# Small parameter vectors loaded as contiguous rows and transposed on the tensor engine, with the remaining parameter loads moved later

A Trainium2 kernel in raw Bass, reviewed for correctness before it was run.

## The reference

~~~python
import math, functools
import jax, jax.numpy as jnp
from jax import lax
import numpy as np
D_MODEL = 1024
BATCH = 1
SEQ = 1024
DEPTH = 1
DEC_BATCH = 8
DEC_SEQ = 1
PAST_LEN = 512
PAGE_SIZE = 128
N_META = 16
N_HEADS = 16
N_KV_HEADS = 4
HEAD_DIM = 64
ATTN_WIDTH = N_HEADS * HEAD_DIM
IDX_HEADS = 4
IDX_DIM = 64
TOP_K_MAX = 256
Q_BLOCK = 128
D_INNER = 2 * D_MODEL
SSD_HEAD_DIM = 64
SSD_HEADS = D_INNER // SSD_HEAD_DIM
SSD_GROUPS = 4
HEADS_PER_GROUP = SSD_HEADS // SSD_GROUPS
D_STATE = 128
CONV_W = 4
CONV_DIM = D_INNER + 2 * SSD_GROUPS * D_STATE
CHUNK = 128
D_FF = ((8 * D_MODEL // 3 + 127) // 128) * 128
EPS = 1e-6
IN_SPLITS = (ATTN_WIDTH, N_KV_HEADS * HEAD_DIM, N_KV_HEADS * HEAD_DIM, IDX_HEADS * IDX_DIM, IDX_DIM, IDX_HEADS,
             D_INNER, CONV_DIM, SSD_HEADS, D_MODEL, D_MODEL)
IN_COLS = sum(IN_SPLITS)
kernel_name = "hybrid_dsa_ssd_macaron_step"
def rmsnorm(x, g):
    xf = x.astype(jnp.float32)
    y = xf * lax.rsqrt(jnp.mean(xf * xf, axis=-1, keepdims=True) + EPS)
    return (y * g.astype(jnp.float32)).astype(x.dtype)
def swiglu(x, g, w_gate, w_up, w_down):
    h = rmsnorm(x, g)
    return (jax.nn.silu(h @ w_gate) * (h @ w_up)) @ w_down
def index_scores(qi, ki, wi, qpos, kpos):
    dots = jnp.einsum('bqhd,bsd->bqhs', qi, ki).astype(jnp.float32) * IDX_DIM ** -0.5
    score = jnp.einsum('bqh,bqhs->bqs', wi.astype(jnp.float32) * IDX_HEADS ** -0.5, jax.nn.relu(dots))
    return jnp.where(kpos[None, None, :] <= qpos[None, :, None], score, -jnp.inf)
def sparse_attend(q, ks, vs, valid):
    b, nq = q.shape[:2]
    qg = q.reshape(b, nq, N_KV_HEADS, N_HEADS // N_KV_HEADS, HEAD_DIM)
    s = jnp.einsum('bqhgd,bqnhd->bqhgn', qg, ks).astype(jnp.float32) * HEAD_DIM ** -0.5
    s = jnp.where(valid[:, :, None, None, :], s, -jnp.inf)
    p = jax.nn.softmax(s, axis=-1).astype(vs.dtype)
    o = jnp.einsum('bqhgn,bqnhd->bqhgd', p, vs)
    return o.reshape(b, nq, ATTN_WIDTH)
def dsa_prompt(q, k, v, qi, ki, wi):
    b, L = q.shape[:2]
    k_top = min(TOP_K_MAX, L // 4)
    n_blk = -(-L // Q_BLOCK)
    pad = n_blk * Q_BLOCK - L
    def blocks(a):
        a = jnp.pad(a, [(0, 0), (0, pad)] + [(0, 0)] * (a.ndim - 2))
        return jnp.moveaxis(a.reshape((b, n_blk, Q_BLOCK) + a.shape[2:]), 1, 0)
    kpos = jnp.arange(L)
    bidx = jnp.arange(b)[:, None, None]
    def one_block(args):
        qb, qib, wib, start = args
        qpos = start + jnp.arange(Q_BLOCK)
        _, idx = lax.top_k(index_scores(qib, ki, wib, qpos, kpos), k_top)
        valid = idx <= qpos[None, :, None]
        return sparse_attend(qb, k[bidx, idx], v[bidx, idx], valid)
    starts = jnp.arange(n_blk) * Q_BLOCK
    out = lax.map(one_block, (blocks(q), blocks(qi), blocks(wi), starts))
    return jnp.moveaxis(out, 0, 1).reshape(b, n_blk * Q_BLOCK, ATTN_WIDTH)[:, :L]
def dsa_sample(q, k, v, qi, ki, wi, cache_k, cache_v, cache_ki, page_table):
    b, T = q.shape[:2]
    P = page_table.shape[1] * PAGE_SIZE
    S = P + T
    k_top = min(TOP_K_MAX, S // 4)
    ki_all = jnp.concatenate([cache_ki[page_table].reshape(b, P, IDX_DIM), ki.astype(cache_ki.dtype)], axis=1)
    qpos = P + jnp.arange(T)
    _, idx = lax.top_k(index_scores(qi, ki_all, wi, qpos, jnp.arange(S)), k_top)
    valid = idx <= qpos[None, :, None]
    bidx = jnp.arange(b)[:, None, None]
    pidx = jnp.minimum(idx, P - 1)
    phys = page_table[bidx, pidx // PAGE_SIZE]
    off = pidx % PAGE_SIZE
    nidx = jnp.clip(idx - P, 0, T - 1)
    from_past = (idx < P)[..., None, None]
    ks = jnp.where(from_past, cache_k[phys, off], k[bidx, nidx])
    vs = jnp.where(from_past, cache_v[phys, off], v[bidx, nidx])
    return sparse_attend(q, ks, vs, valid)
def causal_conv(xbc, prev, w, bias):
    T = xbc.shape[1]
    xp = jnp.concatenate([prev.astype(xbc.dtype), xbc], axis=1)
    out = bias
    for j in range(CONV_W):
        out = out + xp[:, j:j + T] * w[j]
    return jax.nn.silu(out), xp[:, xp.shape[1] - (CONV_W - 1):]
def ssd_scan(x, dt, A, Bm, Cm, h0, chunk):
    b, T, G, E, P = x.shape
    N = Bm.shape[-1]
    nc = T // chunk
    f32 = jnp.float32
    x = x.astype(f32).reshape(b, nc, chunk, G, E, P)
    dt = dt.reshape(b, nc, chunk, G, E)
    Bm = Bm.astype(f32).reshape(b, nc, chunk, G, N)
    Cm = Cm.astype(f32).reshape(b, nc, chunk, G, N)
    acs = jnp.cumsum(dt * A, axis=2)
    causal = jnp.tril(jnp.ones((chunk, chunk), bool))
    seg = acs[:, :, :, None] - acs[:, :, None, :]
    Lmat = jnp.exp(jnp.where(causal[:, :, None, None], seg, -jnp.inf))
    CB = jnp.einsum('bzign,bzjgn->bzijg', Cm, Bm)
    M = CB[..., None] * Lmat * dt[:, :, None]
    y_diag = jnp.einsum('bzijge,bzjgep->bzigep', M, x)
    xw = x * (jnp.exp(acs[:, :, -1:] - acs) * dt)[..., None]
    states = jnp.einsum('bzjgn,bzjgep->bzgepn', Bm, xw)
    chunk_decay = jnp.exp(acs[:, :, -1])
    def step(h, inp):
        s, d = inp
        return h * d[..., None, None] + s, h
    h_last, h_prev = lax.scan(step, h0.astype(f32), (jnp.moveaxis(states, 1, 0), jnp.moveaxis(chunk_decay, 1, 0)))
    h_prev = jnp.moveaxis(h_prev, 0, 1)
    y_off = jnp.einsum('bzign,bzgepn->bzigep', Cm, h_prev) * jnp.exp(acs)[..., None]
    return (y_diag + y_off).reshape(b, T, G, E, P), h_last
def ssd_mixer(xbc, dt_raw, z, h0, dt_bias, a_log, d_skip, g_norm, pad_front, chunk):
    b, T = xbc.shape[:2]
    f32 = jnp.float32
    xs, Bm, Cm = jnp.split(xbc, [D_INNER, D_INNER + SSD_GROUPS * D_STATE], axis=-1)
    xs = xs.astype(f32).reshape(b, T, SSD_GROUPS, HEADS_PER_GROUP, SSD_HEAD_DIM)
    Bm = Bm.reshape(b, T, SSD_GROUPS, D_STATE)
    Cm = Cm.reshape(b, T, SSD_GROUPS, D_STATE)
    dt = jax.nn.softplus(dt_raw.astype(f32) + dt_bias.astype(f32)).reshape(b, T, SSD_GROUPS, HEADS_PER_GROUP)
    A = -jnp.exp(a_log.astype(f32)).reshape(SSD_GROUPS, HEADS_PER_GROUP)
    pad_back = (-(pad_front + T)) % chunk
    def padt(a):
        return jnp.pad(a, [(0, 0), (pad_front, pad_back)] + [(0, 0)] * (a.ndim - 2))
    h0g = h0.reshape(b, SSD_GROUPS, HEADS_PER_GROUP, SSD_HEAD_DIM, D_STATE)
    y, h_last = ssd_scan(padt(xs), padt(dt), A, padt(Bm), padt(Cm), h0g, chunk)
    y = y[:, pad_front:pad_front + T] + d_skip.astype(f32).reshape(SSD_GROUPS, HEADS_PER_GROUP)[:, :, None] * xs
    y = y.reshape(b, T, D_INNER) * jax.nn.silu(z.astype(f32))
    yg = y.reshape(b, T, SSD_GROUPS, D_INNER // SSD_GROUPS)
    yg = yg * lax.rsqrt(jnp.mean(yg * yg, axis=-1, keepdims=True) + EPS)
    y = yg.reshape(b, T, D_INNER) * g_norm.astype(f32)
    return y.astype(xbc.dtype), h_last.reshape(b, SSD_HEADS, SSD_HEAD_DIM, D_STATE).astype(h0.dtype)
def layer_forward(x, attend, conv_prev, h0, pad_front, chunk,
                  g_ffn1, w_ffn1_gate, w_ffn1_up, w_ffn1_down, g_mix, w_in, g_q, g_k,
                  conv_w, conv_b, dt_bias, a_log, d_skip, g_ssd_norm,
                  w_attn_out, w_ssd_out, w_o, g_ffn2, w_ffn2_gate, w_ffn2_up, w_ffn2_down):
    x = x + 0.5 * swiglu(x, g_ffn1, w_ffn1_gate, w_ffn1_up, w_ffn1_down)
    h = rmsnorm(x, g_mix)
    b, T = h.shape[:2]
    offsets = np.cumsum(IN_SPLITS)[:-1].tolist()
    q, k, v, qi, ki, wi, z, xbc, dt_raw, ga, gs = jnp.split(h @ w_in, offsets, axis=-1)
    q = rmsnorm(q.reshape(b, T, N_HEADS, HEAD_DIM), g_q)
    k = rmsnorm(k.reshape(b, T, N_KV_HEADS, HEAD_DIM), g_k)
    v = v.reshape(b, T, N_KV_HEADS, HEAD_DIM)
    qi = qi.reshape(b, T, IDX_HEADS, IDX_DIM)
    attn = attend(q, k, v, qi, ki, wi)
    xbc, conv_state = causal_conv(xbc, conv_prev, conv_w, conv_b)
    ssd, ssm_state = ssd_mixer(xbc, dt_raw, z, h0, dt_bias, a_log, d_skip, g_ssd_norm, pad_front, chunk)
    mixed = jax.nn.sigmoid(ga) * (attn @ w_attn_out) + jax.nn.sigmoid(gs) * (ssd @ w_ssd_out)
    x = x + mixed @ w_o
    x = x + 0.5 * swiglu(x, g_ffn2, w_ffn2_gate, w_ffn2_up, w_ffn2_down)
    return x, k, v, ki, ssm_state, conv_state
def setup_inputs(seed: int = 0) -> dict:
    key = jax.random.key(seed)
    keys = iter(jax.random.split(key, 40))
    def nrm(shape, scale=1.0):
        return scale * jax.random.normal(next(keys), shape, jnp.float32)
    def gain(shape):
        return 1.0 + nrm(shape, 0.05)
    n_pages = PAST_LEN // PAGE_SIZE
    n_used = DEC_BATCH * n_pages
    n_pool = n_used + (n_used + 3) // 4
    page_table = jax.random.permutation(next(keys), n_pool)[:n_used].reshape(DEC_BATCH, n_pages).astype(jnp.int32)
    dt0 = jnp.exp(jax.random.uniform(next(keys), (DEPTH, SSD_HEADS), jnp.float32, math.log(1e-3), math.log(1e-1)))
    dt_bias = dt0 + jnp.log(-jnp.expm1(-dt0))
    a_log = jnp.log(jax.random.uniform(next(keys), (DEPTH, SSD_HEADS), jnp.float32, 1.0, 16.0))
    return {
        "x_prompt": nrm((BATCH, SEQ, D_MODEL)),
        "x_sample": nrm((DEC_BATCH, DEC_SEQ, D_MODEL)),
        "cache_k": nrm((DEPTH, n_pool, PAGE_SIZE, N_KV_HEADS, HEAD_DIM)),
        "cache_v": nrm((DEPTH, n_pool, PAGE_SIZE, N_KV_HEADS, HEAD_DIM)),
        "cache_kidx": nrm((DEPTH, n_pool, PAGE_SIZE, IDX_DIM)),
        "state_ssm": nrm((DEPTH, DEC_BATCH, SSD_HEADS, SSD_HEAD_DIM, D_STATE), 0.1),
        "state_conv": nrm((DEPTH, DEC_BATCH, CONV_W - 1, CONV_DIM)),
        "page_table": page_table,
        "meta_tokens": nrm((N_META, D_MODEL)),
        "g_ffn1": gain((DEPTH, D_MODEL)),
        "w_ffn1_gate": nrm((DEPTH, D_MODEL, D_FF), D_MODEL ** -0.5),
        "w_ffn1_up": nrm((DEPTH, D_MODEL, D_FF), D_MODEL ** -0.5),
        "w_ffn1_down": nrm((DEPTH, D_FF, D_MODEL), D_FF ** -0.5),
        "g_mix": gain((DEPTH, D_MODEL)),
        "w_in": nrm((DEPTH, D_MODEL, IN_COLS), D_MODEL ** -0.5),
        "g_q": gain((DEPTH, HEAD_DIM)),
        "g_k": gain((DEPTH, HEAD_DIM)),
        "conv_w": nrm((DEPTH, CONV_W, CONV_DIM), CONV_W ** -0.5),
        "conv_b": nrm((DEPTH, CONV_DIM), 0.02),
        "dt_bias": dt_bias,
        "a_log": a_log,
        "d_skip": gain((DEPTH, SSD_HEADS)),
        "g_ssd_norm": gain((DEPTH, D_INNER)),
        "w_attn_out": nrm((DEPTH, ATTN_WIDTH, D_MODEL), ATTN_WIDTH ** -0.5),
        "w_ssd_out": nrm((DEPTH, D_INNER, D_MODEL), D_INNER ** -0.5),
        "w_o": nrm((DEPTH, D_MODEL, D_MODEL), D_MODEL ** -0.5),
        "g_ffn2": gain((DEPTH, D_MODEL)),
        "w_ffn2_gate": nrm((DEPTH, D_MODEL, D_FF), D_MODEL ** -0.5),
        "w_ffn2_up": nrm((DEPTH, D_MODEL, D_FF), D_MODEL ** -0.5),
        "w_ffn2_down": nrm((DEPTH, D_FF, D_MODEL), D_FF ** -0.5),
    }
def reference(x_prompt, x_sample, cache_k, cache_v, cache_kidx, state_ssm, state_conv, page_table,
              meta_tokens, g_ffn1, w_ffn1_gate, w_ffn1_up, w_ffn1_down, g_mix, w_in, g_q, g_k,
              conv_w, conv_b, dt_bias, a_log, d_skip, g_ssd_norm, w_attn_out, w_ssd_out, w_o,
              g_ffn2, w_ffn2_gate, w_ffn2_up, w_ffn2_down):
    b = x_prompt.shape[0]
    xp = jnp.concatenate([jnp.broadcast_to(meta_tokens[None].astype(x_prompt.dtype), (b, N_META, D_MODEL)), x_prompt], axis=1)
    xs = x_sample
    kp, vp, kip, hp, cp = [], [], [], [], []
    ks, vs, kis, hs, cs = [], [], [], [], []
    for l in range(DEPTH):
        lw = (g_ffn1[l], w_ffn1_gate[l], w_ffn1_up[l], w_ffn1_down[l], g_mix[l], w_in[l], g_q[l], g_k[l],
              conv_w[l], conv_b[l], dt_bias[l], a_log[l], d_skip[l], g_ssd_norm[l],
              w_attn_out[l], w_ssd_out[l], w_o[l], g_ffn2[l], w_ffn2_gate[l], w_ffn2_up[l], w_ffn2_down[l])
        xp, k1, v1, ki1, h1, c1 = layer_forward(
            xp, dsa_prompt, jnp.zeros((b, CONV_W - 1, CONV_DIM), xp.dtype),
            jnp.zeros((b, SSD_HEADS, SSD_HEAD_DIM, D_STATE), xp.dtype), (-N_META) % CHUNK, CHUNK, *lw)
        kp.append(k1); vp.append(v1); kip.append(ki1); hp.append(h1); cp.append(c1)
        attend_s = functools.partial(dsa_sample, cache_k=cache_k[l], cache_v=cache_v[l],
                                     cache_ki=cache_kidx[l], page_table=page_table)
        xs, k2, v2, ki2, h2, c2 = layer_forward(
            xs, attend_s, state_conv[l], state_ssm[l], 0, min(CHUNK, xs.shape[1]), *lw)
        ks.append(k2); vs.append(v2); kis.append(ki2); hs.append(h2); cs.append(c2)
    y_prompt = xp[:, N_META:]
    y_sample = xs
    return (y_prompt, y_sample,
            jnp.stack(kp), jnp.stack(vp), jnp.stack(kip), jnp.stack(hp), jnp.stack(cp),
            jnp.stack(ks), jnp.stack(vs), jnp.stack(kis), jnp.stack(hs), jnp.stack(cs))
_drawn_inputs = setup_inputs
def setup_inputs(seed=0):
    import zlib
    import numpy as np
    out = dict(_drawn_inputs(seed))
    spreads = {}
    factors = {'g_q': 8.0, 'd_skip': 5.453, 'g_ffn2': 3.16}
    for name, (base, spread) in spreads.items():
        noise = np.random.default_rng([zlib.crc32(name.encode()), seed]).standard_normal(out[name].shape)
        drawn = base * np.exp(spread * noise) if base else spread * noise
        out[name] = __import__('jax').numpy.asarray(drawn.astype(out[name].dtype))
    for name, factor in factors.items():
        out[name] = (out[name] * factor).astype(out[name].dtype)
    return out
~~~

## The kernel before

This version passed the check below.

Parts that the change does not touch are left out, as marked.

~~~python
import functools
from contextlib import ExitStack
import concourse.bass as bass
from concourse import mybir
ALU = mybir.AluOpType
ACT = mybir.ActivationFunctionType
F32 = mybir.dt.float32
F32R = mybir.dt.float32r
BF16 = mybir.dt.bfloat16
I32 = mybir.dt.int32
U32 = mybir.dt.uint32
AX_X = mybir.AxisListType.X
P = 128
D = 1024
KD = D // P
META, SEQ, NS = 16, 1024, 8
L = META + SEQ
T = L + NS
NT = (L + P - 1) // P
LAST = L - (NT - 1) * P
CH = [(0, 352), (352, 352), (704, T - 704)]
HD, NH, NKV = 64, 16, 4
TOPK = min(256, L // 4)
PAGES, PS = 4, 128
PAST = PAGES * PS
TOPK_S = min(256, (PAST + 1) // 4)
DI, DSTATE, SH, SG = 2048, 128, 32, 4
CONVD = DI + 2 * SG * DSTATE
DFF = 2816
NF = DFF // P
EPS = 1e-6
MASKED = -1e30
TAKEN = -3e38
COL = dict(q=0, k=1024, v=1280, qi=1536, kiwi=1792, z=1860, xbc=3908, dt=6980, ga=7012, gs=8036)
FFN_TILES = 3 * NF
N_IN = 16 + 16 + 8 + 8 + 24
TILE_FFN1 = 0
TILE_IN = FFN_TILES
TILE_AO = TILE_IN + N_IN
TILE_SO = TILE_AO + 8
TILE_WO = TILE_SO + 16
TILE_FFN2 = TILE_WO + 8
ORD_FFN1 = 0
ORD_IN = NF
ORD_AO = ORD_IN + N_IN // 2
ORD_SO = ORD_AO + 4
ORD_WO = ORD_SO + 8
# ... lines 48 to 60 left out
def build(nc, A, O):
    ctx = ExitStack()
    with ctx:
        ctx.enter_context(nc.allow_non_contiguous_dma(reason="small parameter vectors"))
        def sem(name):
            return ctx.enter_context(nc.semaphore(name))
        BASE = 16512
# ... lines 68 to 82 left out
        XB = KD * T * 4
        r = Region(BASE, 229344 - BASE)
        hhi = r.take("hhi", [P, KD, T], F32R)
        hlo = r.take("hlo", [P, KD, T], F32R)
        R1 = r.cur
        X = r.take("X", [P, KD, T])
        wraw = r.take("wraw", [P, 2, 1024])
        WHI = r.cur
        whi = r.take("whi", [P, 2, 1024], F32R)
        wlo = r.take("wlo", [P, 2, 1024], F32R)
        ident = r.take("ident", [P, P])
        ones = r.take("ones", [P, P])
        blk = r.take("blk", [P, P])
# ... lines 96 to 98 left out
        rep = r.take("rep", [NS, P])
        g1 = r.take("g1", [P, KD])
        gm = r.take("gm", [P, KD])
        g2 = r.take("g2", [P, KD])
        gq = r.take("gq", [P, 1])
        gk = r.take("gk", [P, 1])
        cw = r.take("cw", [P, CONVD // P, 4])
        cb = r.take("cb", [P, CONVD // P])
        gssd = r.take("gssd", [P, DI // P])
        dsk = r.take("dsk", [P, DI // P])
        eps = r.take("eps", [P, 1])
        dtb = r.take("dtb", [SH, 1])
# ... lines 111 to 118 left out
        AR = r.cur
        AEND = r.end
        XIN = AR + 30976
        sq = at("sq", [P, KD, T], F32, BASE)
        hf = at("hf", [P, KD, T], F32, BASE + XB)
        a = Region(XIN + NT * D * 4, AEND - XIN - NT * D * 4)
        rt = a.take("rt", [P, 3, 352])
# ... lines 126 to 133 left out
        xin = Region(XIN, AEND - XIN).take("xin", [P, NT, D])
        qT = at("qT", [P, KD, T], F32, R1)
        a = Region(AR, AEND - AR)
        kT = a.take("kT", [P, 2, T])
# ... lines 138 to 141 left out
        WID = [min(P * (t + 1), L) for t in range(NT)]
        MOFF = [sum(WID[:t]) for t in range(NT)]
# ... lines 144 to 146 left out
        TREG = a.cur
# ... lines 148 to 156 left out
        XR = 1052
# ... lines 158 to 160 left out
        SCR = max(a2.cur, a.cur)
        a = Region(SCR, AEND - SCR)
        SOFF = {t: sum(WID[2:t]) for t in range(2, NT)}
# ... lines 164 to 167 left out
        nrs = a.take("nrs", [P, 352])
        rtail = at("rtail", [P, CONVD // P, 24], F32, dtT_off)
        top8 = at("top8", [P, 8], F32, AEND - 64)
        held = at("held", [P, 1], F32, AEND - 96)
        a = Region(TREG, AEND - TREG)
        SMP = a.cur
# ... lines 174 to 179 left out
        KOUT = BASE + 32768
# ... lines 181 to 187 left out
        NB = CONVD // P
        NXB = DI // P
# ... lines 190 to 196 left out
        HALFB = NS * PAGES // 2
        a = Region(BASE, 2 * XB)
        k2hi = a.take("k2hi", [P, NKV, L], F32R)
        k2lo = a.take("k2lo", [P, NKV, L], F32R)
        qs = a.take("qs", [P, 2, 2, KD, P], F32R)
        kgA_off = a.cur
        kgA = a.take("kgA", [P, HALFB, 256])
        kgB = at("kgB", [P, HALFB, 256], F32, R1 + XB)
        vg = at("vg", [P, NS * PAGES, 256], F32, BASE)
        a = Region(SMP, kidxg_off - SMP)
# ... lines 207 to 210 left out
        SW = PAST + 8
# ... lines 212 to 220 left out
        TF = 3 * SH
# ... lines 222 to 226 left out
        NCH = 1 + SEQ // P
        ttok = at("ttok", [P, NCH, TF], F32, ki2_off)
        xD = nc.dram_tensor("xD", (D, T), F32).ap()
        zD = nc.dram_tensor("zD", (DI, T), F32).ap()
        gaD = nc.dram_tensor("gaD", (D, T), F32).ap()
        gsD = nc.dram_tensor("gsD", (D, T), F32).ap()
        xcD = nc.dram_tensor("xcD", (CONVD, T), F32).ap()
        acsD = nc.dram_tensor("acsD", (SH, T), F32).ap()
        tokD = nc.dram_tensor("tokD", (L, TF), F32).ap()
        sD = nc.dram_tensor("sD", (DI, T), F32).ap()
        smD = nc.dram_tensor("smD", (2, SH, NS), F32).ap()
        bcD = nc.dram_tensor("bcD", (NS, 2 * SG * DSTATE), F32).ap()
        vnD = O["v_sample"]
        setA = ctx.enter_context(nc.psum_tensor("setA", [P, 3, 512], F32))
        setB = ctx.enter_context(nc.psum_tensor("setB", [P, 3, 512], F32))
        bankC = ctx.enter_context(nc.psum_tensor("bankC", [P, 512], F32))
        bankD = ctx.enter_context(nc.psum_tensor("bankD", [P, 512], F32))
        SETS = [setA, setB]
        CD = [bankC, bankD]
        const_ready = sem("const_ready")
        pool_seq = sem("pool_seq")
        dve_seq = sem("dve_seq")
        params_loaded, g1_loaded = sem("params_loaded"), sem("g1_loaded")
        x_loaded = [sem(f"x_loaded{i}") for i in range(3)]
        xT_done = sem("xT_done")
# ... lines 252 to 268 left out
        N_OUT = [0]
        def store(eng, dst, src):
            N_OUT[0] += 1
            return eng.dma_start(dst, src).then_inc(outs_done, 16)
        def trow(t):
            return t * P, (P if t < NT - 1 else LAST), (P if t < NT - 1 else LAST + NS)
        def col_tile(w, c0):
            return w[:, bass.ds(c0, P)].rearrange("(k p) n -> p k n", p=P)
        def dst_cols(slot, tile=None):
            return (wraw if tile is None else tile)[:, slot, :].rearrange("p (k n) -> p k n", k=KD)
        def load_tile(sp, n, half, slot, src, first=False):
            if not first:
                sp.wait_ge(w_split, n - 1)
            dst = dst_cols(slot) if len(src.shape) == 3 else wraw[:, slot, :]
            sp.dma_start(dst, src).then_inc(raw_loaded[slot], 16)
        def split_tile(pool, n, half, slot, used=None, hi=None, lo=None):
            hi, lo = (whi, wlo) if hi is None else (hi, lo)
# ... lines 286 to 297 left out
        def gemm_tile(pe, n, q, slot, ready=None, free=True, between=None):
            pe.wait_ge(w_split, n + 1)
            for c, (o, w) in enumerate(CH):
                if ready is not None:
                    pe.wait_ge(ready[0], ready[1] + c + 1)
# ... lines 303 to 305 left out
                    mm = products(pe, SETS[slot][:, c, 0:w], whi[:, slot, bass.ts(k, P)],
                                  wlo[:, slot, bass.ts(k, P)], hhi[:, k, o:o + w], hlo[:, k, o:o + w],
                                  k == 0, k == KD - 1)
                mm.then_inc(gemm_done[slot], 1)
                if between is not None:
                    between(c)
        def gemm_pair(pe, n, q, ready, between=None):
            pe.wait_ge(w_split, n + 2)
            for c, (o, w) in enumerate(CH):
                if ready is not None:
                    pe.wait_ge(ready[0], ready[1] + c + 1)
                for j in range(2):
                    if q:
                        pe.wait_ge(gemm_evac[j], 3 * (q - 1) + c + 1)
                    for k in range(KD):
                        mm = products(pe, SETS[j][:, c, 0:w], whi[:, j, bass.ts(k, P)], wlo[:, j, bass.ts(k, P)],
                                      hhi[:, k, o:o + w], hlo[:, k, o:o + w], k == 0, k == KD - 1)
                    mm.then_inc(gemm_done[j], 1)
                if between is not None:
                    between(c)
        def pool_consts(pool, ch):
            for t, val in ((ident, 0.0), (ones, 1.0), (blk, 0.0), (tri, 1.0), (delta8, 0.0), (hm, 0.0), (rep, 1.0),
                           (eps, EPS)):
                ch.run(pool.memset(t[tuple(slice(None) for _ in t.shape)], val))
            ch.run(pool.affine_select(out=ident[:, :], in_=ident[:, :], compare_op=ALU.not_equal, fill=1.0,
                                       base=0, pattern=[[-1, P]], channel_multiplier=1))
            for h in range(2):
                ch.run(pool.memset(blk[h * HD:(h + 1) * HD, h * HD:(h + 1) * HD], 1.0))
                ch.run(pool.memset(hm[h * HD:(h + 1) * HD, h:h + 1], 1.0))
            ch.run(pool.affine_select(out=tri[:, :], in_=tri[:, :], compare_op=ALU.is_ge, fill=0.0,
                                       base=0, pattern=[[1, P]], channel_multiplier=-1))
            ch.run(pool.affine_select(out=delta8[:, :, :], in_=delta8[:, :, :], compare_op=ALU.not_equal, fill=1.0,
                                       base=0, pattern=[[1, NS], [-1, NS]], channel_multiplier=0))
            ch.run(pool.affine_select(out=rep[:, :], in_=rep[:, :], compare_op=ALU.is_ge, fill=0.0,
                                       base=0, pattern=[[1, P]], channel_multiplier=-NH))
            ch.run(pool.affine_select(out=rep[:, :], in_=rep[:, :], compare_op=ALU.is_ge, fill=0.0,
                                       base=NH - 1, pattern=[[-1, P]], channel_multiplier=NH))
            pool.memset(top8[:, :], 0.0).then_inc(const_ready, 1)
        PARAMS = []
        for t, name in ((g1, "g_ffn1"), (gm, "g_mix"), (g2, "g_ffn2")):
            PARAMS.append((t[:, :], A[name][0].rearrange("(k p) -> p k", p=P)))
        for h in range(2):
            hs = slice(h * HD, (h + 1) * HD)
            PARAMS.append((gq[hs, :], A["g_q"][0].rearrange("(p a) -> p a", a=1)))
            PARAMS.append((gk[hs, :], A["g_k"][0].rearrange("(p a) -> p a", a=1)))
            PARAMS.append((dsk[hs, :], A["d_skip"][0].rearrange("(k h) -> h k", h=2)[h].partition_broadcast(HD)))
        for j in range(4):
            PARAMS.append((cw[:, :, j], A["conv_w"][0, j].rearrange("(k p) -> p k", p=P)))
        PARAMS.append((cb[:, :], A["conv_b"][0].rearrange("(k p) -> p k", p=P)))
        PARAMS.append((gssd[:, :], A["g_ssd_norm"][0].rearrange("(k p) -> p k", p=P)))
        PARAMS.append((dtb[:, :], A["dt_bias"][0].rearrange("(p a) -> p a", a=1)))
        PARAMS.append((nega[:, :], A["a_log"][0].rearrange("(p a) -> p a", a=1)))
        PARAMS.append((ptab[:, :], A["page_table"].rearrange("b n -> (b n)").partition_broadcast(P)))
        N_PARAMS = len(PARAMS)
        def act_params(act):
            act.dma_start(*PARAMS[0]).then_inc(g1_loaded, 16)
            for dst, src in PARAMS[1:]:
                act.dma_start(dst, src).then_inc(params_loaded, 16)
        NORMG = [g1, gm, g2]
        def x_complete(eng, r, c):
            if r == 0:
                eng.wait_ge(xT_evac, 6 * c + 6)
            elif r == 1:
                eng.wait_ge(down_evac, 24 * (NI - 1) + KD * (c + 1))
            else:
                for j in range(2):
                    eng.wait_ge(gemm_evac[j], 3 * (ORD_FFN2 - 1) + c + 1)
        def act_square(act, r, c):
            o, w = CH[c]
            x_complete(act, r, c)
            act.activation(sq[:, :, o:o + w], X[:, :, o:o + w], ACT.Square).then_inc(sq_done, 1)
        def act_root(act, r, c):
            w = CH[c][1]
            act.wait_ge(ss_done, 3 * r + c + 1)
            act.activation(rt[:, c, 0:w], setB[:, c, 0:w], ACT.Sqrt, bias=eps[:, 0:1], scale=1.0 / D).then_inc(rt_done, 1)
        def act_round(act, r, c):
            o, w = CH[c]
            for half in range(2):
                ks = slice(4 * half, 4 * half + 4)
                act.wait_ge(hf_done, 6 * r + 2 * c + half + 1)
                act.activation(hhi[:, ks, o:o + w], hf[:, ks, o:o + w], ACT.Identity).then_inc(hr_done, 1)
        def act_norm(act, r):
            act_square(act, r, 0)
            act_square(act, r, 1)
            act_root(act, r, 0)
            act_round(act, r, 0)
            act_square(act, r, 2)
            act_root(act, r, 1)
            act_round(act, r, 1)
            act_root(act, r, 2)
            act_round(act, r, 2)
        def pe_sumsq(pe, r, c):
            o, w = CH[c]
            pe.wait_ge(sq_done, 3 * r + c + 1)
            for k in range(KD):
                mm = pe.matmul(setB[:, c, 0:w], ones[:, :], sq[:, k, o:o + w], start=k == 0, stop=k == KD - 1)
            mm.then_inc(ss_done, 1)
        def dve_recip(v, r, c, ch):
            w = CH[c][1]
            v.wait_ge(rt_done, 3 * r + c + 1)
            ch.run(v.reciprocal(rs[:, c, 0:w], rt[:, c, 0:w]))
        def dve_scale(v, r, c, k):
            o, w = CH[c]
            ins = v.scalar_tensor_tensor(hf[:, k, o:o + w], X[:, k, o:o + w], NORMG[r][:, k:k + 1], rs[:, c, 0:w],
                                         ALU.mult, ALU.mult)
            if k % 4 == 3:
                ins.then_inc(hf_done, 1)
        def dve_low(v, r, c):
            o, w = CH[c]
            for half in range(2):
                ks = slice(4 * half, 4 * half + 4)
                v.wait_ge(hr_done, 6 * r + 2 * c + half + 1)
                ins = v.tensor_tensor(hlo[:, ks, o:o + w], hf[:, ks, o:o + w], hhi[:, ks, o:o + w].bitcast(F32), ALU.subtract)
            ins.then_inc(h_ready, 1)
        def dve_norm(v, r, ch, first=0):
            for c in range(first, 3):
                dve_recip(v, r, c, ch)
                for k in range(KD):
                    dve_scale(v, r, c, k)
                dve_low(v, r, c)
        NI = NF // 2
        def ffn_tiles(f):
            g, u, d = (A["w_ffn1_gate"], A["w_ffn1_up"], A["w_ffn1_down"]) if f == 0 else \
                      (A["w_ffn2_gate"], A["w_ffn2_up"], A["w_ffn2_down"])
# ... lines 430 to 473 left out
        def pe_down(pe, f, n, i, last_ready):
            pe.wait_ge(w_split, n + 2)
            pe.wait_ge(hid_ready, last_ready)
            for m in range(KD):
                for c, (o, w) in enumerate(CH):
                    u = 3 * m + c
                    if u >= 2:
# ... lines 481 to 485 left out
        def pe_down_last(pe, f, n, last_ready):
            pe.wait_ge(w_split, n + 2)
            pe.wait_ge(hid_ready, last_ready)
            for c, (o, w) in enumerate(CH):
                for m in range(KD):
                    u = KD * c + m
# ... lines 492 to 514 left out
        def act_gate(act, f, q, k):
            for c, (o, w) in enumerate(CH):
                act.wait_ge(gemm_done[0], q * 3 + c + 1)
                if not isinstance(k, int) or k > 0:
# ... lines 519 to 527 left out
        def dve_hidden(v, f, q, k, j, hch):
            for c, (o, w) in enumerate(CH):
                v.wait_ge(gemm_done[1], q * 3 + c + 1)
                v.wait_ge(gemm_evac[0], q * 3 + c + 1)
                v.tensor_tensor(hidf[:, o:o + w], sg[:, o:o + w], setB[:, c, 0:w], ALU.mult)\
                    .then_inc(hid_mult, 1)
                v.wait_ge(hid_mult, k * 3 + (f * 3 * NF + c + 1))
# ... lines 535 to 538 left out
        def dve_down(v, f, i):
            for m in range(KD):
                for c, (o, w) in enumerate(CH):
                    u = 3 * m + c
                    v.wait_ge(down_done, i * 24 + (f * 24 * NI + u + 1))
                    v.scalar_tensor_tensor(X[:, m, o:o + w], CD[u % 2][:, 0:w], 0.5, X[:, m, o:o + w],
                                           ALU.mult, ALU.add).then_inc(down_evac, 1)
        def dve_ffn(v, f, ch):
# ... lines 547 to 549 left out
            with v.Fori(0, NI - 1) as i:
                dve_down(v, f, i)
                for k in range(2):
                    dve_hidden(v, f, q0 + 2 + k + i * 2, i * 2 + (2 + k), k, None)
            for c, (o, w) in enumerate(CH):
                for m in range(KD):
                    u = KD * c + m
# ... lines 557 to 581 left out
        HEADS = [(kiwi, None), (dtT, None), (vT, 0), (vT, 1), (qiT, 0), (qiT, 1), (kT, 0), (kT, 1)] + \
                [(qT, j) for j in range(KD)]
        NORM_UNITS = [(t, k, c) for t, k in HEADS[6:] for c in range(3)]
        NU = len(NORM_UNITS)
        IDX_UNITS = [(t, h, o) for t in range(2, NT) for h in range(4) for o in range(0, WID[t], 512)]
        IDX_END = {t: sum(u[0] <= t for u in IDX_UNITS) for t in range(1, NT)}
        IDX_SLOT = [(0, IDX_END[3])] + [(IDX_END[t - 1], IDX_END[t]) for t in range(4, NT)]
        QROWS = [P] * (NT - 1) + [LAST]
# ... lines 590 to 614 left out
        def pe_dt_tokens(pe):
            pe.wait_ge(acs_ready, 1)
            pe.wait_ge(tok_evac, NT + 1)
            for c in range(NCH):
                o, w = tok0(c)
                for k, src in enumerate((dtT, acsT)):
                    mm = pe.transpose(CD[c // 5][0:w, c % 5 * 64 + k * SH:c % 5 * 64 + (k + 1) * SH], src[:, o:o + w],
                                      ident[0:SH, 0:SH])
                if c in (4, NCH - 1):
                    mm.then_inc(tt_done, 1)
# ... lines 625 to 655 left out
        def sp_in(sp):
            n = TILE_IN
            for j in range(16):
                src = head_src(j)
                if isinstance(src, int):
                    load_tile(sp, n + j, 0, j % 2, col_tile(w_in, src))
# ... lines 662 to 745 left out
        def act_in(act):
# ... lines 747 to 763 left out
            def token_out():
                act.wait_ge(tok_evac, NT + 1)
                full = (NT - 1) * P
                def token_stores(dst, src, f):
                    yield dst[0:full, :].rearrange("(t p) f -> p t f", p=P), src[:, 0:NT - 1, 0:f]
                    yield dst[full:L, :], src[0:LAST, NT - 1, 0:f]
# ... lines 770 to 803 left out
            for j in range(2):
# ... lines 805 to 811 left out
                act.dma_start(zD[j * P:(j + 1) * P, :], spill2[:, j, :]).then_inc(slot_out[j], 16)
            act.wait_ge(idx_acc, len(IDX_UNITS))
            q = ORD_IN + 8
            for dst, pairs, func, m0 in ((zD, 8, ACT.Silu, 0), (gaD, 4, ACT.Sigmoid, 8), (gsD, 4, ACT.Sigmoid, 12)):
# ... lines 816 to 818 left out
            def raw(b):
# ... lines 820 to 830 left out
                act.activation(cv[:, j, 0:L], xraw[:, j, 1:1 + L], ACT.Identity, scale=cw[:, b, 0:1],
                               bias=cb[:, b:b + 1]).then_inc(conv_first, 1)
            def out(b):
                j = b % 2
# ... lines 835 to 852 left out
        def dve_in(v, ch):
# ... lines 854 to 863 left out
            def index_operands():
# ... lines 865 to 871 left out
                WSC = (HD ** -0.5) * (4 ** -0.5)
# ... lines 873 to 898 left out
            v.wait_ge(kit_stored, 32)
            v.wait_ge(idx_acc, len(IDX_UNITS))
            v.memset(xraw[:, :, 0:4], 0.0).then_inc(xraw_zero, 1)
            rounds = TOPK // 8
# ... lines 903 to 921 left out
            LATE = (NT - 4, NT - 3, NT - 2)
            EARLY = [t for t in range(2, NT) if t not in LATE]
            CONV_STEPS = CONVD // P // 2 - 1
# ... lines 925 to 950 left out
        GW = DI // SG
        HG = SH // SG
        GB = GW // P
# ... lines 954 to 966 left out
        AU = [(t, pos) for t in range(NT) for pos in range(NH if t < NT - 1 else NKV)]
        UL = (NT - 1) * NH
        QP = P // 4
# ... lines 970 to 977 left out
        FULL = (NT - 1) * P
# ... lines 979 to 986 left out
        DCOUNT = [0]
# ... lines 988 to 995 left out
        HC = CONVD // 2
# ... lines 997 to 1071 left out
        def page_load(sp, dst, cache, i, done):
            src = A[cache][0]
            src = src.rearrange("n s h d -> n s (h d)") if cache != "cache_kidx" else src
            page = sp.value_load(ptab[0:1, i:i + 1], min_val=0, max_val=src.shape[0] - 1)
            sp.dma_start(dst, src[bass.ds(page, 1), :, :].rearrange("a s f -> (a s) f")).then_inc(done, 16)
        def kg_page(i):
            return kgA[:, i, :] if i < HALFB else kgB[:, i - HALFB, :]
# ... lines 1079 to 1147 left out
        def pe_attn(pe):
# ... lines 1149 to 1208 left out
            def outputs(t):
                done = NH * (t + 1) + 2 if t < NT - 1 else len(AU)
                pe.wait_ge(o_evac, NH * (t + 1) if t < NT - 1 else len(AU))
                pe.wait_ge(pt_evac[0], done)
                if DCOUNT[done]:
# ... lines 1214 to 1239 left out
            SC = [setA[:, 0, :], setA[:, 1, :], setB[:, 0, :], setB[:, 1, :]]
# ... lines 1241 to 1303 left out
            mm.then_inc(s_pT, 1)
            pe.transpose(bankD[0:1, 0:P], ps_[:, PAST:PAST + 1], ident[:, :]).then_inc(s_pT, 1)
            pe.wait_ge(s_pTe, 2)
            pe.wait_ge(vflat_loaded, 16)
# ... lines 1308 to 1318 left out
        def act_attn(act):
# ... lines 1320 to 1322 left out
            def query_high(t):
                qn = QROWS[t]
                for h in range(2):
                    hs = slice(h * HD, h * HD + HD)
                    if t >= 2:
                        act.wait_ge(s_done, NH * (t - 1))
                    act.activation(query_tile(hs, t, h), qT[hs, :, t * P:t * P + qn], ACT.Identity).then_inc(qs_hi, 1)
            def key_high(i):
                kv, h = i // 2, i % 2
                act.activation(k2hi[h * HD:h * HD + HD, kv, :], kT[kv % 2 * HD:kv % 2 * HD + HD, kv // 2, 0:L],
                               ACT.Identity).then_inc(k2_hi, 1)
            query_high(0)
            for i in range(4):
                key_high(i)
            act.wait_ge(tail_done, 1)
            for i in range(2):
                act.activation(csT[:, 12 * i:12 * i + 12, :], CD[i][:, 0:288].rearrange("p (b c) -> p b c", c=24),
                               ACT.Identity).then_inc(tail_evac, 1)
            def outputs(t):
                for half in range(2):
                    act.wait_ge(ot_done, 2 * t + half + 1)
                    if t < NT - 1:
                        act.activation(qT[:, 4 * half:4 * half + 4, t * P:(t + 1) * P],
                                       CD[half][:, :].rearrange("p (k q) -> p k q", q=P), ACT.Identity).then_inc(ot_evac, 1)
                    else:
                        act.activation(qT[:, 4 * half:4 * half + 4, FULL:L],
# ... lines 1349 to 1380 left out
            SC = [setA[:, 0, :], setA[:, 1, :], setB[:, 0, :], setB[:, 1, :]]
# ... lines 1382 to 1389 left out
            for t in range(NT + 1):
                w = QROWS[t] if t < NT else NS
                act.wait_ge(kt_done, t + 1)
                dst = kout[0:w, t, :] if t < NT else ksam[:, :]
                act.activation(dst, CD[t % 2][0:w, 0:256], ACT.Identity).then_inc(kt_evac, 1)
            act.wait_ge(tail_done, 2)
            for i in range(2):
# ... lines 1397 to 1410 left out
        def dve_attn(v, ch):
# ... lines 1412 to 1456 left out
            SUMS = {(2, 0): 0, (3, 0): 1, (4, 0): 2, (4, 8): 3, (5, 4): 4, (6, 0): 5, (6, 8): 6, (7, 0): 7}
# ... lines 1458 to 1480 left out
            result(len(AU) - 1)
            v.wait_ge(o_evac, len(AU))
            v.wait_ge(ot_evac, 2 * NT)
            for k in range(2):
# ... lines 1485 to 1487 left out
            ch.settle()
            v.tensor_scalar(smn[:, :], ident[:, 0:4], 0.0, None, ALU.mult).then_inc(s_rdy, 1)
            for b in range(NS):
                for c in range(2):
# ... lines 1492 to 1737 left out
        def act_ssd(act):
# ... lines 1739 to 1759 left out
            def ssq_copy(c, g, slot):
                w = width(c)
                wait_u(act, ssq_done, c, g, 0)
                if g == 0 and not (isinstance(c, int) and c < 2):
                    act.wait_ge(norm_ready, c * SG - SG)
                act.activation(ss4[:, slot, g, 0:w], bankD[:, 0:w], ACT.Identity).then_inc(ssq_copied, 1)
                if g == SG - 1:
                    act.wait_ge(ssq_copied, c * 4 + 4)
# ... lines 1768 to 1783 left out
            def part_high(c, ys):
                o, w = CH[c]
                act.wait_ge(y_done, ys)
                act.activation(hhi[:, :, o:o + w], qT[:, :, o:o + w], ACT.Identity).then_inc(part_hi, 1)
            exps(0, 0, 0, 0)
            over_chunks(act, step)
# ... lines 1790 to 1827 left out
        def dve_ssd(v, ch):
# ... lines 1829 to 1899 left out
            v.wait_ge(seg_ready, SG * NCH)
            for c, (o, w) in enumerate(CH):
                v.wait_ge(part_hi, c + 1)
                v.tensor_tensor(hlo[:, :, o:o + w], qT[:, :, o:o + w], hhi[:, :, o:o + w].bitcast(F32),
# ... lines 1904 to 1907 left out
            for m in range(NXB // 4):
                v.wait_ge(fin_done, m + 1)
                v.tensor_copy(fin_st[:, m, :, :], CD[m % 2][:, :].rearrange("p (b n) -> p b n", n=P))\
                    .then_inc(fin_evac, 1)
        mixed = at("mixed", [P, KD, T], F32, R1)
        a = Region(AR, AEND - AR)
        sraw = a.take("sraw", [P, KD, T])
# ... lines 1915 to 1922 left out
        PART_ORD = [ORD_AO, ORD_SO, ORD_SO + 4, ORD_WO]
        def load_residual(sp, k):
            sp.dma_start(xre[:, k, :], xD[k * P:(k + 1) * P, :]).then_inc(sraw_loaded, 16)
        def sp_tail(sp):
# ... lines 1927 to 1957 left out
            for t in range(NT):
                s = t % 2
                sp.wait_ge(y_evac[0], t + 1)
                sp.wait_ge(y_evac[1], t + 1)
                r0 = max(0, t * P - META)
                if t < NT - 1:
                    sp.dma_start(O["y_prompt"][0, r0:(t + 1) * P - META, :], yout[META if t == 0 else 0:P, s, :])\
                        .then_inc(slot_out[s], 16)
                else:
                    sp.dma_start(O["y_prompt"][0, r0:SEQ, :], yout[0:LAST, s, :]).then_inc(slot_out[s], 16)
                    sp.dma_start(O["y_sample"].rearrange("b s d -> (b s) d"), yout[LAST:LAST + NS, s, :])\
                        .then_inc(slot_out[s], 16)
# ... lines 1970 to 1976 left out
        def pe_tail(pe):
# ... lines 1978 to 1989 left out
            for t in range(NT):
# ... lines 1991 to 1994 left out
                for k in range(KD):
                    mm = pe.transpose(SETS[t % 2][0:w, k // 4, k % 4 * P:(k % 4 + 1) * P], X[:, k, o:o + w], ident[:, :])
                mm.then_inc(y_T, 1)
        def act_high(act, s, c):
            o, w = CH[c]
            act.wait_ge(mix_ready, 3 * (KD - 1) + c + 1)
            act.wait_ge(gemm_done[1], 3 * (PART_ORD[s] - 1) + c + 1)
            act.activation(hhi[:, :, o:o + w], mixed[:, :, o:o + w], ACT.Identity).then_inc(part_hi, 1)
        def act_high_scaled(act, s, c):
            o, w = CH[c]
            act.wait_ge(sraw_loaded, 16 * s)
            act.wait_ge(gemm_done[1], 3 * (PART_ORD[s] - 1) + c + 1)
            for k in range(KD):
                b = KD * (s - 1) + k
                ins = act.activation(hhi[:, k, o:o + w], sraw[:, k, o:o + w], ACT.Identity, scale=gssd[:, b:b + 1])
            ins.then_inc(part_hi, 1)
        def dve_part_scaled(v, s, src):
            for c, (o, w) in enumerate(CH):
                v.wait_ge(part_hi, 3 * s + c + 1)
                for k in range(KD):
                    b = KD * (s - 1) + k
                    ins = v.scalar_tensor_tensor(hlo[:, k, o:o + w], src[:, k, o:o + w], gssd[:, b:b + 1],
                                                 hhi[:, k, o:o + w].bitcast(F32), ALU.mult, ALU.subtract)
                ins.then_inc(part_ready, 1)
        def dve_low_part(v, s, src, c):
            o, w = CH[c]
            v.wait_ge(part_hi, 3 * s + c + 1)
            v.tensor_tensor(hlo[:, :, o:o + w], src[:, :, o:o + w], hhi[:, :, o:o + w].bitcast(F32),
                            ALU.subtract).then_inc(part_ready, 1)
        def act_tail(act):
            def load_gates(m):
                for c, (o, w) in enumerate(CH):
                    if m:
                        act.wait_ge(mix_ready, 3 * (m - 1) + c + 1)
                    for k, g_ in enumerate((gaD, gsD)):
                        act.dma_start(gates[:, c, k, 0:w], g_[m * P:(m + 1) * P, o:o + w]).then_inc(gates_loaded[c], 16)
            def evac(dst, s, i, c):
                o, w = CH[c]
                act.wait_ge(gemm_done[i % 2], 3 * (PART_ORD[s] + i // 2) + c + 1)
                act.activation(dst[:, i, o:o + w], SETS[i % 2][:, c, 0:w], ACT.Identity).then_inc(gemm_evac[i % 2], 1)
            for s, dst in ((0, mixed), (1, acc)):
                for i in range(KD - 1):
# ... lines 2037 to 2051 left out
        def y_copy(eng, half):
            for t in range(NT):
# ... lines 2054 to 2056 left out
                if t >= 2:
                    eng.wait_ge(slot_out[s], 16 * (t // 2) + Y_OUT0[s])
                dst, src = yout[0:w, s, half * 512:(half + 1) * 512], SETS[s][0:w, half, :]
                ins = eng.tensor_copy(dst, src) if half == 0 else eng.activation(dst, src, ACT.Identity)
                ins.then_inc(y_evac[half], 1)
        def dve_tail(v, ch):
# ... lines 2063 to 2090 left out
            for c in range(3):
                if c == 2:
                    dve_recip(v, 2, 0, ch)
                    for k in range(KD):
                        dve_scale(v, 2, 0, k)
                for m in range(KD - 2, KD):
                    residual(m, c)
            dve_low(v, 2, 0)
            dve_norm(v, 2, ch, 1)
            dve_ffn(v, 1, ch)
            y_copy(v, 0)
        block = ctx.enter_context(nc.Block())
        @block.sync
        def _(sp):
            sp.dma_start(xin[0:META, 0, :], A["meta_tokens"]).then_inc(x_loaded[0], 16)
            sp.dma_start(xin[META:P, 0, :], A["x_prompt"][0, 0:P - META, :]).then_inc(x_loaded[0], 16)
            for t in range(1, NT - 1):
                sp.dma_start(xin[:, t, :], A["x_prompt"][0, t * P - META:(t + 1) * P - META, :]).then_inc(x_loaded[t // 3], 16)
            sp.dma_start(xin[0:LAST, NT - 1, :], A["x_prompt"][0, SEQ - LAST:SEQ, :]).then_inc(x_loaded[2], 16)
            sp.dma_start(xin[LAST:LAST + NS, NT - 1, :], A["x_sample"].rearrange("b s d -> (b s) d"))\
                .then_inc(x_loaded[2], 16)
            sp_ffn(sp, 0)
            sp_in(sp)
            sp_attn(sp)
            sp_ssd(sp)
            sp_tail(sp)
        @block.gpsimd
        def _(pool):
            ch = Chain(pool, pool_seq)
            pool_consts(pool, ch)
            pool_ffn(pool, 0)
            pool_in(pool, ch)
            pool_attn(pool, ch)
            pool_ssd(pool, ch)
            pool_tail(pool, ch)
        @block.tensor
        def _(pe):
            pe.wait_ge(const_ready, 1)
            for t in range(NT):
                if t == 6:
                    pe_sumsq(pe, 0, 0)
                o, _, w = trow(t)
                pe.wait_ge(x_loaded[t // 3], 48 if 3 <= t < 6 else 64)
                for half in range(2):
                    u = 2 * t + half
                    if u >= 2:
                        pe.wait_ge(xT_evac, u - 1)
                    for k in range(4):
                        mm = pe.transpose(CD[half][:, k * P:k * P + w], xin[0:w, t, (4 * half + k) * P:(4 * half + k + 1) * P],
                                          ident[0:w, 0:w])
                    mm.then_inc(xT_done, 1)
            pe_sumsq(pe, 0, 1)
            pe_ffn(pe, 0)
            pe_in(pe)
            pe_attn(pe)
            pe_ssd(pe)
            pe_tail(pe)
        @block.scalar
        def _(act):
            act_params(act)
            act.wait_ge(const_ready, 1)
            act_norm(act, 0)
            act_ffn(act, 0)
            act_in(act)
            act_attn(act)
            act_ssd(act)
            act_tail(act)
        @block.vector
        def _(v):
            ch = Chain(v, dve_seq)
            for t in range(NT):
                o, _, w = trow(t)
                for half in range(2):
                    v.wait_ge(xT_done, 2 * t + half + 1)
                    v.tensor_copy(X[:, 4 * half:4 * half + 4, o:o + w],
                                  CD[half][:, :].rearrange("p (k n) -> p k n", k=4)[:, :, 0:w]).then_inc(xT_evac, 1)
            v.wait_ge(g1_loaded, 16)
            dve_norm(v, 0, ch)
            v.wait_ge(params_loaded, 16 * (N_PARAMS - 1))
            dve_ffn(v, 0, ch)
            dve_in(v, ch)
            dve_attn(v, ch)
            dve_ssd(v, ch)
            dve_tail(v, ch)
            v.wait_ge(outs_done, 16 * N_OUT[0])
_INS = ["x_prompt", "x_sample", "cache_k", "cache_v", "cache_kidx", "state_ssm", "state_conv", "page_table",
        "meta_tokens", "g_ffn1", "w_ffn1_gate", "w_ffn1_up", "w_ffn1_down", "g_mix", "w_in", "g_q", "g_k",
        "conv_w", "conv_b", "dt_bias", "a_log", "d_skip", "g_ssd_norm", "w_attn_out", "w_ssd_out", "w_o",
        "g_ffn2", "w_ffn2_gate", "w_ffn2_up", "w_ffn2_down"]
_OUTS = [("y_prompt", (1, SEQ, D)), ("y_sample", (NS, 1, D)),
         ("k_prompt", (1, 1, L, NKV, HD)), ("v_prompt", (1, 1, L, NKV, HD)), ("kidx_prompt", (1, 1, L, HD)),
         ("ssm_prompt", (1, 1, SH, HD, DSTATE)), ("conv_prompt", (1, 1, 3, CONVD)),
         ("k_sample", (1, NS, 1, NKV, HD)), ("v_sample", (1, NS, 1, NKV, HD)), ("kidx_sample", (1, NS, 1, HD)),
         ("ssm_sample", (1, NS, SH, HD, DSTATE)), ("conv_sample", (1, NS, 3, CONVD))]
def kernel(**inputs):
    import numpy as np
    import concourse.bacc as bacc
    from concourse.bass_utils import run_bass_kernel_spmd
    nc = bacc.Bacc("TRN2", target_bir_lowering=False, num_devices=1)
    arrays, ins, outs = {}, {}, {}
    for name in _INS:
        a = np.ascontiguousarray(inputs[name])
        arrays["in_" + name] = a
        ins[name] = nc.dram_tensor("in_" + name, a.shape, mybir.dt.from_np(a.dtype), kind="ExternalInput").ap()
    for name, shape in _OUTS:
        outs[name] = nc.dram_tensor("out_" + name, shape, F32, kind="ExternalOutput").ap()
    build(nc, ins, outs)
    r = run_bass_kernel_spmd(nc, [arrays], core_ids=[0])
    return tuple(r.results[0]["out_" + name] for name, _ in _OUTS)
~~~

## The change

The per-channel vectors (three norm gains, the convolution bias and taps, the SSD gain) were loaded with element-strided DMAs at the head of the scalar queue. They now arrive as contiguous 512-byte rows in two staging tiles. Two PE transposes put them into `setB`, and ScalarE copies them into `g1`, `gm`, `g2`, `cb`, `gssd` and `cw`. The nine remaining small loads are issued after the first two squares of the opening norm, so the start of the kernel waits for fewer tiny descriptors.

~~~diff
--- before.py
+++ after.py
@@ -341,26 +341,38 @@
             ch.run(pool.affine_select(out=rep[:, :], in_=rep[:, :], compare_op=ALU.is_ge, fill=0.0,
                                        base=NH - 1, pattern=[[-1, P]], channel_multiplier=NH))
             pool.memset(top8[:, :], 0.0).then_inc(const_ready, 1)
         PARAMS = []
-        for t, name in ((g1, "g_ffn1"), (gm, "g_mix"), (g2, "g_ffn2")):
-            PARAMS.append((t[:, :], A[name][0].rearrange("(k p) -> p k", p=P)))
         for h in range(2):
             hs = slice(h * HD, (h + 1) * HD)
             PARAMS.append((gq[hs, :], A["g_q"][0].rearrange("(p a) -> p a", a=1)))
             PARAMS.append((gk[hs, :], A["g_k"][0].rearrange("(p a) -> p a", a=1)))
             PARAMS.append((dsk[hs, :], A["d_skip"][0].rearrange("(k h) -> h k", h=2)[h].partition_broadcast(HD)))
-        for j in range(4):
-            PARAMS.append((cw[:, :, j], A["conv_w"][0, j].rearrange("(k p) -> p k", p=P)))
-        PARAMS.append((cb[:, :], A["conv_b"][0].rearrange("(k p) -> p k", p=P)))
-        PARAMS.append((gssd[:, :], A["g_ssd_norm"][0].rearrange("(k p) -> p k", p=P)))
         PARAMS.append((dtb[:, :], A["dt_bias"][0].rearrange("(p a) -> p a", a=1)))
         PARAMS.append((nega[:, :], A["a_log"][0].rearrange("(p a) -> p a", a=1)))
         PARAMS.append((ptab[:, :], A["page_table"].rearrange("b n -> (b n)").partition_broadcast(P)))
         N_PARAMS = len(PARAMS)
+        ROWS = [(g1, "g_ffn1", 0, KD), (gm, "g_mix", KD, KD), (g2, "g_ffn2", 2 * KD, KD),
+                (cb, "conv_b", 3 * KD, CONVD // P), (gssd, "g_ssd_norm", 3 * KD + CONVD // P, DI // P)]
+        NROWS, NTAPS = 3 * KD + CONVD // P + DI // P, 4 * (CONVD // P)
+        vrows = at("vrows", [NROWS, P], F32, R1 + XB)
+        trows = at("trows", [NTAPS, P], F32, WHI)
+        rows_loaded, rows_T, rows_evac = sem("rows_loaded"), sem("rows_T"), sem("rows_evac")
+        def act_rows(act):
+            for _, name, r0, n in ROWS:
+                act.dma_start(vrows[r0:r0 + n, :], A[name][0].rearrange("(k p) -> k p", p=P)).then_inc(rows_loaded, 16)
+            act.dma_start(trows[:, :], A["conv_w"][0].rearrange("j (k p) -> (j k) p", p=P)).then_inc(rows_loaded, 16)
+            act.wait_ge(rows_T, 1)
+            for i, (dst, _, r0, n) in enumerate(ROWS):
+                act.activation(dst[:, :], setB[:, 0, r0:r0 + n], ACT.Identity).then_inc(g1_loaded if i == 0 else rows_evac, 1)
+            act.activation(cw[:, :, :], setB[:, 1, 0:NTAPS].rearrange("p (j k) -> p k j", j=4), ACT.Identity)\
+                .then_inc(rows_evac, 1)
+        def pe_rows(pe):
+            pe.wait_ge(rows_loaded, 96)
+            pe.transpose(setB[:, 0, 0:NROWS], vrows[:, :], ident[0:NROWS, 0:NROWS])
+            pe.transpose(setB[:, 1, 0:NTAPS], trows[:, :], ident[0:NTAPS, 0:NTAPS]).then_inc(rows_T, 1)
         def act_params(act):
-            act.dma_start(*PARAMS[0]).then_inc(g1_loaded, 16)
-            for dst, src in PARAMS[1:]:
+            for dst, src in PARAMS:
                 act.dma_start(dst, src).then_inc(params_loaded, 16)
         NORMG = [g1, gm, g2]
         def x_complete(eng, r, c):
             if r == 0:
@@ -386,8 +398,10 @@
                 act.activation(hhi[:, ks, o:o + w], hf[:, ks, o:o + w], ACT.Identity).then_inc(hr_done, 1)
         def act_norm(act, r):
             act_square(act, r, 0)
             act_square(act, r, 1)
+            if r == 0:
+                act_params(act)
             act_root(act, r, 0)
             act_round(act, r, 0)
             act_square(act, r, 2)
             act_root(act, r, 1)
@@ -2126,9 +2140,12 @@
         @block.tensor
         def _(pe):
             pe.wait_ge(const_ready, 1)
             for t in range(NT):
+                if t == 3:
+                    pe_rows(pe)
                 if t == 6:
+                    pe.wait_ge(rows_evac, len(ROWS))
                     pe_sumsq(pe, 0, 0)
                 o, _, w = trow(t)
                 pe.wait_ge(x_loaded[t // 3], 48 if 3 <= t < 6 else 64)
                 for half in range(2):
@@ -2146,9 +2163,9 @@
             pe_ssd(pe)
             pe_tail(pe)
         @block.scalar
         def _(act):
-            act_params(act)
+            act_rows(act)
             act.wait_ge(const_ready, 1)
             act_norm(act, 0)
             act_ffn(act, 0)
             act_in(act)
@@ -2163,11 +2180,12 @@
                 for half in range(2):
                     v.wait_ge(xT_done, 2 * t + half + 1)
                     v.tensor_copy(X[:, 4 * half:4 * half + 4, o:o + w],
                                   CD[half][:, :].rearrange("p (k n) -> p k n", k=4)[:, :, 0:w]).then_inc(xT_evac, 1)
-            v.wait_ge(g1_loaded, 16)
+            v.wait_ge(g1_loaded, 1)
             dve_norm(v, 0, ch)
-            v.wait_ge(params_loaded, 16 * (N_PARAMS - 1))
+            v.wait_ge(params_loaded, 16 * N_PARAMS)
+            v.wait_ge(rows_evac, len(ROWS))
             dve_ffn(v, 0, ch)
             dve_in(v, ch)
             dve_attn(v, ch)
             dve_ssd(v, ch)
~~~

## The check

The check is the build for the chip, then a run in the instruction-level simulator with its race detector on. The run must end, and the outputs must be finite and agree with the reference within bounds. The ways it can end:

A. it passes
B. a data race: two accesses to the same memory (SBUF, PSUM or DRAM) that nothing orders, a PSUM bank conflict among them
C. a semaphore race: a wait that different increments can meet, or an increment or clear that is not ordered with a wait and can change what the wait sees
D. deadlock or hang: instructions wait on each other for ever, whether the build finds the cycle, the simulator stops, or the run times out
E. NaN or inf turns up in an output or on the way
F. wrong values: finite, but they differ from the reference by more than the check allows
G. a read of memory that was never written or still holds another tile's data, or an access out of bounds
H. the build refuses the kernel: no space, an operand or instruction that the hardware rules do not allow, or a check of the builder such as low-precision accumulation
I. the chip stops the program with an error

## The review, before the run

**Staging memory (highest risk).** `vrows` is placed at `R1 + XB` and `trows` at `WHI`.
- With `BASE = 16512` and `XB = 8*1048*4 = 33536`, `hhi` and `hlo` end at `R1 = 83584`. `X` then fills 83584 to 117120.
- The next take is `wraw`, so `R1 + XB = 117120` is the first byte of `wraw` slot 0. `vrows` covers partitions 0–63, bytes 117120 to 117632.
- `WHI` is the start of `whi` slot 0. `trows` covers 96 partitions and the first 512 bytes there.

Both slots are live from the start of the kernel.
- The sync program issues the x loads, none of which waits, and then enters `sp_ffn(sp, 0)`.
- `load_tile` guards a slot only with `if not first: sp.wait_ge(w_split, n - 1)`. For tile 0 there is no earlier split to wait for, so the DMA into `wraw[:, 0, :]` goes out at once. It writes 4096 bytes on each of 128 partitions, over all of `vrows`.
- The row DMAs come from the scalar queue and signal only `rows_loaded`, whose only visible waiter is PE. The diff adds no wait on `rows_loaded` or `rows_T` to the sync or gpsimd programs.

Three pairs are therefore unordered:
1. the scalar-queue write of `vrows` against the sync-queue write of weight tile 0;
2. PE's `pe.transpose(setB[:, 0, 0:NROWS], vrows[:, :], ...)` against that weight write;
3. PE's read of `trows`, and the DMA that fills it, against the Pool split of tile 0 into `whi[:, 0, :]`. That split needs only `raw_loaded[0]` and the Pool's own constants.

The Trainium skill's page "DMA: Bandwidth & Descriptors" says DMAs from different issuers share the same 16 engines and interleave. Only a completion semaphore orders them. PE reaches `pe_rows` at `t == 3`, after three x tiles are transposed, so the window is wide. If the overwrite lands first, `g1`, `gm`, `g2`, `cb` and `gssd` receive gate weights. The reverse order corrupts the weight tile. An address-based race detector should report this before any value comparison.

One closing argument remains: a wait in the omitted body of `sp_ffn` that happens to follow PE's fourth x tile. The old kernel had no reason for one, since nothing else used `wraw` in this phase.

**PSUM.** `pe_rows` writes `setB` banks 0 and 1. `pe_sumsq(pe, 0, 0)` reuses bank 0 after `pe.wait_ge(rows_evac, len(ROWS))`. Four of the five `ROWS` copies raise `rows_evac` and the `cw` copy adds one, giving 5. The `g1` copy precedes them on in-order ScalarE. Safe.

**Semaphores.** Six row DMAs give 96, matching `pe.wait_ge(rows_loaded, 96)`. `g1_loaded` now rises by 1 and DVE waits for 1. `N_PARAMS` is 6 + 3 = 9, all on `params_loaded`, and DVE waits for `16 * N_PARAMS`. Safe, provided no omitted line keeps an old count.

**Deadlock.** ScalarE waits for `rows_T`. PE reaches it through the row loads, which ScalarE issues before that wait, and through x loads, DVE evacuations and constants, none of which needs ScalarE. DVE's x evacuations do not wait for `g1`. Safe.

**Later readers.** DVE waits for `rows_evac` and `params_loaded` before `dve_ffn`. Later users of `cw`, `cb` and `gssd` were ordered through DVE before, and still are.

**Shapes and layout.** `NROWS` is 24 + 24 + 16 = 64 and `NTAPS` is 96, both within 128 partitions. The row ranges tile 0–64 with no gap. `"j (k p) -> (j k) p"` merges contiguous strides. The evacuation view `"p (j k) -> p k j"` matches `cw[P, 24, 4]`. The transpose identities are sized correctly.

**Numerics.** fp32 transposes and Identity copies already serve this kernel's other data. No concern.

Least trust: the addresses of `vrows` and `trows`.

Chances: A 8%, B 82%, C 2%, D 1%, E 1%, F 4%, G 1%, H 1%, I 0%.

Forecast: B.

## The result

The version failed with a data race.

~~~text
RaceCondition: Single-core race (core 0)
WRITE(wraw_52) without proper synchronization with prior op WRITE(vrows_157) that updates rows_loaded to 16, but this WRITE only waited on rows_loaded >= 0. Both are SDMA packets (numbered per (queue, engine) ring, over the whole run, in the order their producers registered them): prior is packets on HWDGE queue of Activation (qActDynamicHW) engines 0,1,2,3,4,5,6,7 (#0 on engine 0); current is packets on HWDGE queue of SP (qSPDynamicHW) engines 0,1,2,3,4,5,6,7,8,9,10,11,12,13,14,15 (#11 on engine 0): different DMA queues, and nothing but a waited semaphore orders packets across queues. Remedy: [cut]
Prior Instruction I-12752 : ACT DMACopy out=[dt.float32@vrows_157_set:[[128, 8], [1, 128]]] in=[dt.float32@in_g_ffn1_set:[[128, 8], [1, 128]]] queue=qActDynamicHW mode=Copy oob_is_err=True cce_op=AluOpType.bypass single_packet=False ant_dge_precooked=True  update:S[rows_loaded]+=16
Current Instruction I-209 :  SP DMACopy out=[dt.float32@wraw_52_set:[[2048, 128], [128, 8], [1, 128]]] in=[dt.float32@in_w_ffn1_gate_set:[[2816, 128], [360448, 8], [1, 128]]] queue=qSPDynamicHW mode=Copy oob_is_err=True cce_op=AluOpType.bypass single_packet=False ant_dge_precooked=True  update:S[raw_loaded0]+=16
~~~

## The repair

A later version passed the same check. Against the failing version:

~~~diff
--- before.py
+++ after.py
@@ -348,20 +348,20 @@
             PARAMS.append((gk[hs, :], A["g_k"][0].rearrange("(p a) -> p a", a=1)))
             PARAMS.append((dsk[hs, :], A["d_skip"][0].rearrange("(k h) -> h k", h=2)[h].partition_broadcast(HD)))
         PARAMS.append((dtb[:, :], A["dt_bias"][0].rearrange("(p a) -> p a", a=1)))
         PARAMS.append((nega[:, :], A["a_log"][0].rearrange("(p a) -> p a", a=1)))
         PARAMS.append((ptab[:, :], A["page_table"].rearrange("b n -> (b n)").partition_broadcast(P)))
         N_PARAMS = len(PARAMS)
         ROWS = [(g1, "g_ffn1", 0, KD), (gm, "g_mix", KD, KD), (g2, "g_ffn2", 2 * KD, KD),
                 (cb, "conv_b", 3 * KD, CONVD // P), (gssd, "g_ssd_norm", 3 * KD + CONVD // P, DI // P)]
         NROWS, NTAPS = 3 * KD + CONVD // P + DI // P, 4 * (CONVD // P)
-        vrows = at("vrows", [NROWS, P], F32, R1 + XB)
-        trows = at("trows", [NTAPS, P], F32, WHI)
+        vrows = at("vrows", [NROWS, P], F32, AR)
+        trows = at("trows", [NTAPS, P], F32, AR + 8192)
         rows_loaded, rows_T, rows_evac = sem("rows_loaded"), sem("rows_T"), sem("rows_evac")
         def act_rows(act):
             for _, name, r0, n in ROWS:
                 act.dma_start(vrows[r0:r0 + n, :], A[name][0].rearrange("(k p) -> k p", p=P)).then_inc(rows_loaded, 16)
             act.dma_start(trows[:, :], A["conv_w"][0].rearrange("j (k p) -> (j k) p", p=P)).then_inc(rows_loaded, 16)
             act.wait_ge(rows_T, 1)
             for i, (dst, _, r0, n) in enumerate(ROWS):
                 act.activation(dst[:, :], setB[:, 0, r0:r0 + n], ACT.Identity).then_inc(g1_loaded if i == 0 else rows_evac, 1)
             act.activation(cw[:, :, :], setB[:, 1, 0:NTAPS].rearrange("p (j k) -> p k j", j=4), ACT.Identity)\
~~~

## Why

**The fault.** Two lines place staging tiles over weight slots that are filled from the start of the kernel: `vrows = at("vrows", [NROWS, P], F32, R1 + XB)` and `trows = at("trows", [NTAPS, P], F32, WHI)`.

**The addresses.** `T` is 1048, so `XB = KD * T * 4` is 33536. `hhi` and `hlo` fill two such blocks from 16512, which puts `R1` at 83584. `X` runs from there to 117120, and the next take is `wraw`.

So `R1 + XB` is the first byte of `wraw` slot 0. `vrows` takes 512 bytes there on 64 partitions, and a weight tile writes 4096 bytes of that slot on 128 partitions. `WHI` is recorded just before `whi` is taken, so `trows` lies on `whi` slot 0 in the same way. The region code is left out, so unpadded takes are inferred; the tool's overlap of `wraw_52` and `vrows_157` agrees.

**The events.** ScalarE opens with `act_rows(act)`, whose row DMAs wait for nothing. The first writes `vrows[0:8, :]` from `g_ffn1` and raises `rows_loaded` to 16. This is the tool's prior instruction, on eight engines for its eight rows.

The sync program issues its x loads without waits and enters `sp_ffn(sp, 0)`. The tool's current instruction is a DMA from `in_w_ffn1_gate` into `wraw_52`, updating `raw_loaded0`.

The x loads number 2 + 7 + 2 = 11. If each puts one packet on engine 0 (#0 to #10), the reported #11 is the first weight tile. The wait in `load_tile` is skipped when `first` is set, and the message shows no wait on `rows_loaded` at all: `only waited on rows_loaded >= 0`. The two writes sit on different queues with no semaphore between them.

**What made the slot unsafe.** The passing version let the first weight load go early. The change put a new user into that slot and added waits on `rows_loaded` and `rows_T` only to PE and ScalarE, none visible in the sync or gpsimd programs.

**The repair.** It changes only the two address lines, to `AR` and `AR + 8192`. With 512 bytes each, both tiles end well below `XIN = AR + 30976`, so they miss `xin`, `wraw` and `whi`.

This is a cure: the accesses no longer share bytes, so no ordering between them is needed. It adds no semaphore and keeps the early weight prefetch. `kT` and `sraw` later reuse the area from `AR`. The passing run reported no conflict with this reuse or with whatever the left-out lines place there.

**What was not at fault.** The six row DMAs, the `96` wait, the transposes, the `rows_evac` counts, the later `act_params` call and the changed `g1_loaded` and `params_loaded` waits all stay in the version that passes.

**What is not settled.** Only the `vrows` write pair was reported. Whether the check would also have reported `trows` against the Pool split of `whi` slot 0 was not run separately, since both addresses moved together. Making the sync and gpsimd programs wait for `rows_T` before their first tile would also order the accesses, at the cost of a later first weight load (not run).

## On a chip

It could do real harm on a chip: the Trainium skill's page "DMA: Bandwidth & Descriptors" says nothing orders DMAs across engines or queues except a waited completion semaphore. By the code, weights landing over the rows before PE's transpose would reach the gains and biases, while rows landing after the weight tile but before the split reads it would corrupt part of it. No chip run is shown, so how often either order would occur is open.

## The review in hindsight

The review was right, and its first pair is the one the tool reported. The deciding step was to compute `R1 + XB` as 117120, identify it as `wraw` slot 0, and then ask when that slot is first written. It found that `load_tile` has no earlier split to wait for on tile 0, and that nothing visible in the sync program waits on `rows_loaded` or `rows_T`.

It rightly kept one doubt open, a wait inside the left-out body of `sp_ffn`; the tool's `rows_loaded >= 0` closed it for the row loads.

One step was firmer than the code allowed. The claim that the Pool split "needs only `raw_loaded[0]` and the Pool's own constants" concerns `split_tile`, most of which is left out. The run neither confirms nor refutes the `trows` pair by itself, so that should have been marked as inference. The forecast did not depend on it.

## What to carry to other kernels

When a change overlays a temporary tile on an existing address, compute its byte range and list every tile on those bytes, with the first time each is written. A double-buffered weight slot may be busy from the start if its first load skips the reuse wait. Completion semaphores on the new loads order only the engines that wait on them, directly or through a later semaphore, and DMAs from the scalar and sync queues are unordered against each other without such a wait. Moving the staging to other bytes removes this conflict without delaying the prefetch, but the earlier and later users of the new bytes must then be checked in the same way.
